# A change to a kernel

A Trainium2 kernel in raw Bass. Each change is traced through the code before it is run; then its result is given, and at the end why.

## The inputs

From the reference program:

~~~python
D_MODEL = 1024
BATCH = 1
SEQ = 1024
DEPTH = 2
N_META = 16
N_A_LAYERS = DEPTH // 2
N_B_LAYERS = DEPTH - N_A_LAYERS
SSM_GROUP = 16
SSM_GROUPS = D_MODEL // SSM_GROUP
SSM_STATE = 64
DT_MIN = 1e-3
DT_MAX = 1e-1
HEAD_DIM = 64
N_Q_HEADS = D_MODEL // HEAD_DIM
N_KV_HEADS = 4
GQA_GROUP = N_Q_HEADS // N_KV_HEADS
KV_DIM = N_KV_HEADS * HEAD_DIM
WINDOW = 128
BLOCK = 128
PAD_FRONT = BLOCK - N_META
NEG = -1e30
N_EXPERT_GROUPS = 4
EXPERTS_PER_GROUP = 8
N_EXPERTS = N_EXPERT_GROUPS * EXPERTS_PER_GROUP
TOP_K = 2
D_EXPERT = D_MODEL // 2
MOE_BLOCK = 128
RMS_EPS = 1e-6
kernel_name = 'yoco_s5_swa_sink_hier_moe'
F32 = jnp.float32
_drawn_inputs = setup_inputs
def setup_inputs(seed: int = 0) -> dict:
    key = jax.random.key(seed)
    ks = iter(jax.random.split(key, 40))
    nrm = lambda shape, s: jax.random.normal(next(ks), shape, F32) * s
    G, P, C = SSM_GROUPS, SSM_STATE, SSM_GROUP
    a_im0 = jnp.pi * jnp.arange(P, dtype=F32)
    return {
        'x': nrm((BATCH, SEQ, D_MODEL), 1.0),
        'meta_tokens': nrm((N_META, D_MODEL), 1.0),
        'norm_mix': 1.0 + nrm((DEPTH, D_MODEL), 0.02),
        'norm_ffn': 1.0 + nrm((DEPTH, D_MODEL), 0.02),
        'norm_kv': 1.0 + nrm((D_MODEL,), 0.02),
        'norm_final': 1.0 + nrm((D_MODEL,), 0.02),
        'ssm_a_re': -0.5 * jnp.exp(nrm((N_A_LAYERS, G, P), 0.05)),
        'ssm_a_im': a_im0 + nrm((N_A_LAYERS, G, P), 0.01),
        'ssm_log_dt': jax.random.uniform(next(ks), (N_A_LAYERS, G), F32,
                                         minval=math.log(DT_MIN), maxval=math.log(DT_MAX)),
        'ssm_b_re': nrm((N_A_LAYERS, G, P, C), (2 * C) ** -0.5),
        'ssm_b_im': nrm((N_A_LAYERS, G, P, C), (2 * C) ** -0.5),
        'ssm_c_re': nrm((N_A_LAYERS, G, C, P), P ** -0.5),
        'ssm_c_im': nrm((N_A_LAYERS, G, C, P), P ** -0.5),
        'ssm_d': nrm((N_A_LAYERS, D_MODEL), 1.0),
        'ssm_w_glu': nrm((N_A_LAYERS, D_MODEL, 2 * D_MODEL), D_MODEL ** -0.5),
        'w_kv': nrm((D_MODEL, 2 * KV_DIM), D_MODEL ** -0.5),
        'b_kv': nrm((2 * KV_DIM,), 0.01),
        'w_q': nrm((N_B_LAYERS, D_MODEL, D_MODEL), D_MODEL ** -0.5),
        'b_q': nrm((N_B_LAYERS, D_MODEL), 0.01),
        'attn_sinks': nrm((N_B_LAYERS, N_Q_HEADS), 1.0),
        'w_o': nrm((N_B_LAYERS, D_MODEL, D_MODEL), D_MODEL ** -0.5),
        'b_o': nrm((N_B_LAYERS, D_MODEL), 0.01),
        'moe_w_grp': nrm((DEPTH, D_MODEL, N_EXPERT_GROUPS), D_MODEL ** -0.5),
        'moe_b_grp': nrm((DEPTH, N_EXPERT_GROUPS), 0.01),
        'moe_w_exp': nrm((DEPTH, D_MODEL, N_EXPERTS), D_MODEL ** -0.5),
        'moe_b_exp': nrm((DEPTH, N_EXPERTS), 0.01),
        'moe_w_gate': nrm((DEPTH, N_EXPERTS, D_MODEL, D_EXPERT), D_MODEL ** -0.5),
        'moe_w_up': nrm((DEPTH, N_EXPERTS, D_MODEL, D_EXPERT), D_MODEL ** -0.5),
        'moe_w_down': nrm((DEPTH, N_EXPERTS, D_EXPERT, D_MODEL), D_EXPERT ** -0.5),
    }
def setup_inputs(seed=0):
    import zlib
    import numpy as np
    out = dict(_drawn_inputs(seed))
    spreads = {}
    factors = {'norm_kv': 3.253,
     'norm_final': 7.325,
     'ssm_a_re': 39.04,
     'b_q': 6.917,
     'attn_sinks': 5.462,
     'b_kv': 6.367,
     'b_o': 5.643}
    for name, (base, spread) in spreads.items():
        noise = np.random.default_rng([zlib.crc32(name.encode()), seed]).standard_normal(out[name].shape)
        drawn = base * np.exp(spread * noise) if base else spread * noise
        out[name] = __import__('jax').numpy.asarray(drawn.astype(out[name].dtype))
    for name, factor in factors.items():
        out[name] = (out[name] * factor).astype(out[name].dtype)
    return out
~~~

## The kernel

This version passes the check below. Parts that the changes do not touch are left out, as marked.

~~~python
import math
from contextlib import ExitStack
import numpy as np
import concourse.bass as bass
from concourse import mybir
F32 = mybir.dt.float32
F32R = mybir.dt.float32r
I32 = mybir.dt.int32
U32 = mybir.dt.uint32
ALU = mybir.AluOpType
ACT = mybir.ActivationFunctionType
AX = mybir.AxisListType
D = 1024
SEQ = 1024
N_META = 16
T_ALL = SEQ + N_META
P = 128
DC = D // P
XT = SEQ // P
# ... lines 20 to 22 left out
S = 64
# ... lines 24 to 35 left out
def tile_rows(i):
    return P if i < XT else N_META
def tile_chunk0(i):
    return N_META // L + i * (P // L) if i < XT else 0
# ... lines 40 to 44 left out
    def sem(name):
        sems.append(nc.alloc_semaphore(name=prefix + name))
        return sems[-1]
    ctx.callback(clear)
    return sem
def make_identity(nc, pool, ident, sem):
    nc.gpsimd.memset(ident[:], 0.0).then_inc(sem, 1)
    pool.wait_ge(sem, 1)
    nc.gpsimd.affine_select(out=ident[:], in_=ident[:], compare_op=ALU.not_equal, fill=1.0, base=0,
                            pattern=[[-1, P]], channel_multiplier=1).then_inc(sem, 1)
def phase_ssm(nc, t):
    NT = XT + 1
# ... lines 57 to 61 left out
    with ExitStack() as ctx:
        def sb(name, shape, dt=F32):
            return ctx.enter_context(nc.sbuf_tensor("ssm_" + name, shape, dt))
        sem = semaphore_source(nc, ctx, "ssm_")
        ident = sb("ident", [P, P])
# ... lines 67 to 117 left out
        ident_step, consts_set, pads_set, pool_step, dve_step = (
            sem(x) for x in ("ident_step", "consts_set", "pads_set", "pool_step", "dve_step"))
# ... lines 120 to 140 left out
        def _(sp):
# ... lines 142 to 144 left out
            sp.dma_start(gmix, t["norm_mix"][0].partition_broadcast(P)).then_inc(gmix_in, 16)
# ... lines 146 to 156 left out
            sp.dma_start(dcol[:, :], t["ssm_d"][0].rearrange("(g c) -> c g", c=C),
                         allow_slow_non_contiguous=True).then_inc(b_in, 16)
            for i in range(2, NT):
                sp.wait_ge(xn_done, i - 1)
                src = t["x"][0, i * P:(i + 1) * P, :] if i < XT else t["meta_tokens"]
# ... lines 162 to 198 left out
        def _(pool):
            nc.gpsimd.memset(mhalf[:], -0.5).then_inc(consts_set, 1)
            nc.gpsimd.memset(halfpi[:], math.pi / 2).then_inc(consts_set, 1)
            make_identity(nc, pool, ident, ident_step)
# ... lines 203 to 296 left out
        def _(dve):
            steps = [0]
            def link(ins):
                ins.then_inc(dve_step, 1)
                steps[0] += 1
                dve.wait_ge(dve_step, steps[0])
# ... lines 303 to 407 left out
            link(V.tensor_tensor(dd, ident[0:C, 0:C].unsqueeze(1).to_broadcast([C, G, C]),
# ... lines 409 to 472 left out
        def _(pe):
            T = nc.tensor
            pe.wait_ge(ident_step, 2)
            pe.wait_ge(c_in, 16 * 16)
            for part in range(2):
                for q in range(4):
                    last = T.transpose(psr[:, part, q * P:(q + 1) * P], c_raw[:, part, q, :], ident[:])
            last.then_inc(ct_done, 1)
            pe.wait_ge(aq_ready, 1)
            for q in range(4):
                last = T.transpose(psr[:, 2, q * J:(q + 1) * J], lam[:, 12 + q, :], ident[0:J, 0:J])
            last.then_inc(aq_t, 1)
            for i in range(NT):
# ... lines 486 to 489 left out
                for c in range(DC):
                    last = T.transpose(pst[:, i % 2, c * P:c * P + n], xn[0:n, i % 2, c * P:(c + 1) * P],
                                       ident[0:n, 0:n])
# ... lines 493 to 496 left out
            for j in range(J + 1):
                if j < J:
                    if j >= 2:
                        pe.wait_ge(vt_done, j - 1)
                    for q, v in enumerate((v_re, v_im)):
                        last = T.transpose(pst[:, j % 2, q * P:(q + 1) * P],
                                           v[:, j].rearrange("p k c -> p (k c)"), ident[:])
                    last.then_inc(vt_mm, 1)
                if j >= 1:
# ... lines 506 to 509 left out
                    for r in range(2):
                        for q in range(2):
                            last = T.matmul(psr[r * S:(r + 1) * S, 2 + i % 2, q * NCH:(q + 1) * NCH],
# ... lines 513 to 518 left out
            for q in range(NH):
# ... lines 520 to 522 left out
                for gi in range(4):
                    j = 4 * (q // 2) + gi
                    T.matmul(psr[0:C, q % 4, gi * P:(gi + 1) * P], bb_st[:, r, j, :],
                             (ca_re, ca_ni)[r][:, j, 0:L, :].rearrange("p k c -> p (k c)"),
                             start=True, stop=False)
                    last = T.matmul(psr[0:C, q % 4, gi * P:gi * P + C], ident[0:C, 0:C], dd[:, 2 * j + r, :],
# ... lines 529 to 532 left out
            for y in range(NY):
                if y >= 4:
                    pe.wait_ge(z_done, y - 3)
                for k, g in enumerate(y_groups(y)):
                    r, j = g % 2, g // 2
                    out = psr[:, y % 4, k * NCH:(k + 1) * NCH]
                    T.matmul(out, tm[:, g, :], uc[:, g, :], start=True, stop=False)
                    last = T.matmul(out, (ca_re, ca_ni)[r][:, j, 1:, :].rearrange("p k c -> p (k c)"),
                                    st4[:, r, j, 0:NCH], start=False, stop=True)
                last.then_inc(y_mm, 1)
def phase_glu(nc, t):
    NT = XT + 1
# ... lines 545 to 549 left out
    with ExitStack() as ctx:
        def sb(name, shape, dt=F32):
            return ctx.enter_context(nc.sbuf_tensor("glu_" + name, shape, dt))
        sem = semaphore_source(nc, ctx, "glu_")
# ... lines 554 to 567 left out
        def _(sp):
# ... lines 569 to 578 left out
            for i in range(NT):
                n = tile_rows(i)
                src = t["x"][0, i * P:(i + 1) * P, :] if i < XT else t["meta_tokens"]
# ... lines 582 to 618 left out
                    V.tensor_tensor(w_lo[:, q % 2, cs, :], w_raw[:, half].rearrange("p c v m -> p c (v m)"),
                                    w_hi[:, q % 2, cs, :].bitcast(F32), ALU.subtract).then_inc(w_lo_done, 1)
            for c in range(DC):
                dve.wait_ge(z_hi_done, c + 1)
                V.tensor_tensor(z_lo[:, c, :].rearrange("p (n s) -> p n s", s=L),
                                z_raw[:, c % 2].rearrange("p s n -> p n s"),
                                z_hi[:, c, :].bitcast(F32).rearrange("p (n s) -> p n s", s=L),
                                ALU.subtract).then_inc(z_lo_done, 1)
                if c == 1:
                    split_w(0)
            dve.wait_ge(h_in, 16 * NT)
            for q in range(NQ):
                if q + 1 < NQ:
                    split_w(q + 1)
                for i in range(NT):
                    k, n = q * NT + i, tile_rows(i)
                    dve.wait_ge(sig_done, k + 1)
                    if k >= 2:
                        dve.wait_ge(h_done, k - 1)
                    V.tensor_tensor(val[0:n, k % 2, :], acc[0:n, k % BANKS, 0:QW], sig[0:n, k % 2, :],
                                    ALU.mult).then_inc(val_done, 1)
                    dve.wait_ge(val_done, k + 1)
                    hq = h[0:n, i, q * QW:(q + 1) * QW]
                    V.tensor_tensor(hq, hq, val[0:n, k % 2, :], ALU.add).then_inc(h_done, 1)
        @block.tensor
        def _(pe):
            def products(q, i, c):
                n = tile_rows(i)
                pos = N_META + i * P if i < XT else 0
                out = acc[0:n, (q * NT + i) % BANKS, :]
                zh, zl = z_hi[:, c, pos:pos + n], z_lo[:, c, pos:pos + n]
                wh, wl = w_hi[:, q % 2, c, :], w_lo[:, q % 2, c, :]
                nc.tensor.matmul(out, zh, wh, start=(c == 0), stop=False)
                nc.tensor.matmul(out, zl, wh, start=False, stop=False)
                return nc.tensor.matmul(out, zh, wl, start=False, stop=(c == DC - 1))
            for c in range(DC):
                pe.wait_ge(z_lo_done, c + 1)
                pe.wait_ge(w_lo_done, 2 * c // DC + 1)
                for i in range(BANKS):
                    last = products(0, i, c)
                    if c == DC - 1:
                        last.then_inc(acc_done, 1)
            for q in range(NQ):
                pe.wait_ge(w_lo_done, 2 * (q + 1))
                for i in range(BANKS if q == 0 else 0, NT):
                    k = q * NT + i
                    if k >= BANKS:
                        pe.wait_ge(val_done, k - BANKS + 1)
                    for c in range(DC):
                        last = products(q, i, c)
                    last.then_inc(acc_done, 1)
# ... lines 670 to 675 stand in the diff
NO_TOKEN = 8192
def phase_moe(nc, t, layer, out=None):
    NT = XT + 1 if layer == 0 else XT
    last_layer = out is not None
    KC = DC // 2
    FW = FC // 2
    COLS = RT * N_EXP
    ROWS = SEQ + (N_META if layer == 0 else 0)
    XB = 3
    NB = 6
    h = t["h"]
    xn_dram, y_dram = t[f"xn_dram{layer}"], t[f"y_dram{layer}"]
    w_gate = t["moe_w_gate"][layer].rearrange("e (p c) f -> e p c f", c=DC)
    w_up = t["moe_w_up"][layer].rearrange("e (p c) f -> e p c f", c=DC)
    w_down = t["moe_w_down"][layer].rearrange("e (p c) d -> e p c d", c=FC)
    with ExitStack() as ctx:
        def sb(name, shape, dt=F32):
            return ctx.enter_context(nc.sbuf_tensor(f"moe{layer}_{name}", shape, dt))
        def ps(name, banks):
            return ctx.enter_context(nc.psum_tensor(f"moe{layer}_{name}", [P, banks * 512], F32))
        sem = semaphore_source(nc, ctx, f"moe{layer}_")
        ident = sb("ident", [P, P])
        ones = sb("ones", [P, P])
        tri = sb("tri", [P, P])
        mhalf = sb("mhalf", [P, 1])
        work = sb("work", [P, 6 * D])
        xn = work[:, 0:XB * D].rearrange("p (b d) -> p b d", b=XB)
        gain = work[:, 3 * D:4 * D]
# ... lines 704 to 711 stand in the diff
        gates = sb("gates", [P, 2, NT])
        w4, ohg, eg = (sb(x, [P, NT, N_GRP]) for x in ("w4", "ohg", "eg"))
        w8, sel, oh1, oh2 = (sb(x, [P, NT, E_GRP]) for x in ("w8", "sel", "oh1", "oh2"))
        big = sb("big", [P, NT, N_EXP])
        msk = sb("msk", [P, 2, NT, N_EXP])
        msum = sb("msum", [P, NT, N_EXP])
        pfx = sb("pfx", [P, NT, N_EXP])
        cum = sb("cum", [P, NT, N_EXP])
        ge = sb("ge", [P, NT, RT - 1])
        ohr = sb("ohr", [P, NT, RT])
        oh_slot = sb("oh_slot", [P, 4, P])
        iota_i = sb("iota_i", [P, COLS], I32)
        iota_p1 = sb("iota_p1", [P, 1])
        desc = sb("desc", [P, E_GRP])
        thr = sb("thr", [P, RT - 1])
        iota_r = sb("iota_r", [P, RT])
        iota_m = sb("iota_m", [P, P])
        iota_c = sb("iota_c", [P, COLS])
        code = sb("code", [P, 2, NT])
        act_f = sb("act_f", [P, COLS - N_EXP])
        act_p = sb("act_p", [P, COLS - N_EXP])
        act_o = sb("act_o", [P, COLS - N_EXP])
        ones_r = sb("ones_r", [P, COLS - N_EXP])
        over = sb("over", [P, 2])
        slot_f = sb("slot_f", [P, COLS])
        idx_out = sb("idx_out", [P, COLS], I32)
        idx_in = sb("idx_in", [P, COLS], I32)
        tile_col = sb("tile_col", [1, 2 * N_EXP], I32)
        tile_exp = sb("tile_exp", [1, 2 * N_EXP], I32)
        n_more = sb("n_more", [1, 1], I32)
        raw = sb("raw", [P, 6, KC * F])
        hi, lo = (sb(x, [P, 3, KC * F], F32R) for x in ("hi", "lo"))
        gi = sb("gi", [P, 1], I32)
        unit = sb("unit", [P, 2])
        si = sb("si", [P, 1], I32)
        xg = sb("xg", [P, D])
# ... lines 748 to 765 stand in the diff
        hi_done, lo_done, w_used = (sem(x) for x in ("hi_done", "lo_done", "w_used"))
        ix_step, xg_in, xt_mm, xt_hi, xt_lo, silu_done, hid_done, ht_mm, ht_hi, ht_lo, y_done, y_out = (
            sem(x) for x in ("ix_step", "xg_in", "xt_mm", "xt_hi", "xt_lo", "silu_done", "hid_done",
                             "ht_mm", "ht_hi", "ht_lo", "y_done", "y_out"))
        yc_in = [sem(f"yc_in{b}") for b in range(NB)]
        y_free, h_new, fin_sq, fin_rstd, fin_done, out_done = (
            sem(x) for x in ("y_free", "h_new", "fin_sq", "fin_rstd", "fin_done", "out_done"))
        yc = raw[:, :, :].rearrange("p k (c d) -> p k c d", c=2)
        EARLY = (5, 6, 7)
        def first_pieces(k):
# ... lines 776 to 781 stand in the diff
            def load(k, expert):
                if k < 4:
                    src = (w_gate, w_up)[k // 2][expert][:, KC * (k % 2):KC * (k % 2 + 1), :]
                else:
                    src = w_down[expert][:, FW * (k - 4):FW * (k - 3), :]
                sp.dma_start(raw[:, k, :].rearrange("p (c f) -> p c f", c=KC if k < 4 else FW),
                             src).then_inc(raw_in[k], 16)
            sp.dma_start(gain, t["norm_ffn"][layer].partition_broadcast(P)).then_inc(gain_in, 16)
            sp.dma_start(w_rt[:, :, 0:N_GRP],
# ... lines 791 to 798 stand in the diff
                if i < NB:
                    load(i, 0)
            for k in range(4):
                sp.wait_ge(lo_done, first_pieces(k) + 1)
                load(k, 1)
            sp.wait_ge(list_ready, 1)
            n_q = sp.value_load(n_more[0:1, 0:1], min_val=0, max_val=N_EXP) + N_EXP
            def load_of(k, tile, number):
                expert = sp.value_load(tile_exp[0:1, bass.ds(tile, 1)], min_val=0, max_val=N_EXP - 1)
                for i, kk in enumerate(k):
                    sp.wait_ge(lo_done, number + (i - NB + 1))
                    sp.wait_ge(list_ready, 1)
                    src_e = bass.ds(expert, 1)
                    if kk < 4:
                        src = (w_gate, w_up)[kk // 2][src_e][:, :, KC * (kk % 2):KC * (kk % 2 + 1), :]
                    else:
                        src = w_down[src_e][:, :, FW * (kk - 4):FW * (kk - 3), :]
                    sp.dma_start(raw[:, kk, :].rearrange("p (c f) -> p c f", c=KC if kk < 4 else FW),
                                 src.rearrange("o p c f -> (o p) c f")).then_inc(raw_in[kk], 16)
            with sp.Fori(2, n_q) as e:
                load_of(range(4), e, e * 6)
                load_of(range(4, 6), e - 1, e * 6 + 4)
            load_of(range(4, 6), n_q - 1, n_q * 6 + 4)
            if last_layer:
                sp.dma_start(gain, t["norm_final"].partition_broadcast(P)).then_inc(gain_in, 16)
            sp.wait_ge(y_free, n_q + 1)
            for i in range(NT):
                if i >= NB:
                    sp.wait_ge(h_new, 2 * (i - NB + 1))
                sp.dma_start(yc[0:rows(i), i % NB],
                             y_dram[2 * i * P:2 * (i * P + rows(i)), :].rearrange("(p k) d -> p k d", k=2)
                             ).then_inc(yc_in[i % NB], 16)
            if last_layer:
                for i in range(NT):
                    sp.wait_ge(fin_done, i + 1)
                    sp.dma_start(out[0, i * P:(i + 1) * P, :], h[:, i, :]).then_inc(out_done, 16)
                sp.wait_ge(out_done, 16 * NT)
            for b in range(XB):
                sp.wait_ge(xn_out[b], 16 * ((NT + XB - 1 - b) // XB))
        @block.gpsimd
        def _(pool):
            G_ = nc.gpsimd
            G_.memset(y[:, 0:1], 0.0).then_inc(y_free, 1)
            G_.memset(mhalf[:], -0.5).then_inc(consts_set, 1)
            make_identity(nc, pool, ident, ident_step)
            G_.memset(ones[:], 1.0).then_inc(consts_set, 1)
            G_.memset(ones_r[:], 1.0).then_inc(consts_set, 1)
            pool.wait_ge(consts_set, 2)
            G_.affine_select(out=tri[:], in_=ones[:], compare_op=ALU.is_gt, fill=0.0, base=0,
                             pattern=[[1, P]], channel_multiplier=-1).then_inc(consts_set, 1)
            n_pool = [0]
            def link(ins):
                ins.then_inc(pool_step, 1)
                n_pool[0] += 1
                pool.wait_ge(pool_step, n_pool[0])
# ... lines 854 to 869 left out
            for i in range(NT):
                pool.wait_ge(squares_done, i + 1)
                s_i, r_i = ss[0:rows(i), i:i + 1], rstd[0:rows(i), i:i + 1]
                link(G_.tensor_scalar(s_i, s_i, 1.0 / D, EPS, ALU.mult, ALU.add))
                G_.tensor_tensor(r_i, s_i, mhalf[0:rows(i), :], ALU.pow).then_inc(rstd_done, 1)
# ... lines 875 to 919 left out
        def _(act):
            A = nc.scalar
            def squares(i):
                if i:
                    act.wait_ge(squares_done, i)
                A.activation(xg[0:rows(i)], h[0:rows(i), i, :], ACT.Square,
                             accum_out=ss[0:rows(i), i:i + 1]).then_inc(squares_done, 1)
            squares(0)
            for i in range(NT):
                if i + 1 < NT:
                    squares(i + 1)
                act.wait_ge(xt_mm_r, i + 1)
                if i >= 2:
                    act.wait_ge(lg_mm, i - 1)
                n = rows(i)
                A.copy(xt_r[:, i % 2, :, 0:n],
                       ps_r[i % 2].rearrange("p (c m) -> p c m", c=DC)[:, :, 0:n]).then_inc(xt_cp_r, 1)
# ... lines 937 to 940 left out
            act.wait_ge(exp_ready, 1)
            A.activation(eg[:, :, :], eg[:, :, :], ACT.Exp).then_inc(exp_done, 1)
            act.wait_ge(exp_ready, 2)
            A.activation(col["e2"][:, :], col["e2"][:, :], ACT.Exp).then_inc(exp_done, 1)
# ... lines 945 to 955 left out
            def silu_of(e):
                act.wait_ge(w_used, 4 if isinstance(e, int) and e == 0 else e * 6 + 2)
                A.activation(silu[:, :], ps_g[:, :], ACT.Silu).then_inc(silu_done, 1)
            def hidden_hi_part(e):
                act.wait_ge(ht_mm, e + 1)
                A.copy(h_hi[:, :, :].rearrange("p c m -> p (c m)"), ps_ht[:, :]).then_inc(ht_hi, 1)
            def store_y(e, used):
                act.wait_ge(w_used, used)
                act.wait_ge(y_free, e + 1)
                A.copy(y[:, :], ps_y[:, :]).then_inc(y_done, 1)
            x_hi_part(0)
            split_hi(first_pieces(3), 3, 16)
            silu_of(0)
            x_hi_part(1)
            for k in range(3):
                split_hi(6 + k, k, 32)
            hidden_hi_part(0)
            with act.Fori(1, n_q - 1) as e:
                split_hi(e * 6 + 3, 3, e * 16 + 16)
                split_hi(e * 6 + 4, 4, e * 16)
                act.wait_ge(hid_done, e)
                silu_of(e)
                split_hi(e * 6 + 5, 5, e * 16)
                x_hi_part(e + 1)
                for k in range(3):
                    split_hi(e * 6 + 6 + k, k, e * 16 + 32)
                hidden_hi_part(e)
                store_y(e - 1, e * 6 + 6)
            split_hi(n_q * 6 - 3, 3, n_q * 16)
            split_hi(n_q * 6 - 2, 4, n_q * 16 - 16)
            act.wait_ge(hid_done, n_q - 1)
            silu_of(n_q - 1)
            split_hi(n_q * 6 - 1, 5, n_q * 16 - 16)
            for k in range(2):
                act.wait_ge(raw_in[4 + k], n_q * 16)
                act.wait_ge(w_used, n_q * 6 + k - 2)
                A.copy(hi[:, k, :], raw[:, 4 + k, :]).then_inc(hi_done, 1)
            hidden_hi_part(n_q - 1)
            store_y(n_q - 2, n_q * 6)
            store_y(n_q - 1, n_q * 6 + 2)
            if last_layer:
                for i in range(NT):
                    act.wait_ge(h_new, 2 * (i + 1))
                    if i:
                        act.wait_ge(fin_sq, i)
                    A.activation(xg[:, :], h[:, i, :], ACT.Square, accum_out=ss[:, i:i + 1]).then_inc(fin_sq, 1)
        @block.vector
        def _(dve):
            V = nc.vector
            n_dve = [0]
            def link(ins):
                ins.then_inc(dve_step, 1)
# ... lines 1008 to 1020 stand in the diff
                V.tensor_tensor(lo[:, n % 3, :], raw[:, k, :], hi[:, n % 3, :].bitcast(F32),
                                ALU.subtract).then_inc(lo_done, 3 if k == 0 else 1)
            for i in range(NT):
                n = rows(i)
                dve.wait_ge(rstd_done, i + 1)
                if i >= XB:
                    dve.wait_ge(xt_mm_r, i - XB + 1)
                    dve.wait_ge(xn_out[i % XB], 16 * (i // XB))
                V.scalar_tensor_tensor(xn[0:n, i % XB, :], h[0:n, i, :], rstd[0:n, i:i + 1], gain[0:n, :],
                                       ALU.mult, ALU.mult).then_inc(xn_done, 1)
                if i >= 2:
                    logits(i - 2)
                if i - 1 in EARLY:
                    first_lo(EARLY.index(i - 1))
            if NT - 1 in EARLY:
                first_lo(EARLY.index(NT - 1))
            logits(NT - 2)
            logits(NT - 1)
            dve.wait_ge(lg_done, NT)
            dve.wait_ge(iotas_set, 1)
            def over_last(x, n):
                return x.unsqueeze(2).to_broadcast([P, NT, n])
            def first_max(values, n, top, weights, onehot):
                link(V.reduce_max(top, values, AX.X))
                link(V.tensor_tensor(weights, values, over_last(top, n), ALU.is_equal))
                link(V.tensor_tensor(weights, weights,
                                     desc[:, E_GRP - n:].unsqueeze(1).to_broadcast([P, NT, n]), ALU.mult))
                link(V.reduce_max(col["mw"][:, :], weights, AX.X))
                link(V.tensor_tensor(onehot, weights, over_last(col["mw"][:, :], n), ALU.is_equal))
            lg_g = lg[:, :, 0:N_GRP]
            first_max(lg_g, N_GRP, col["gmax"][:, :], w4[:, :, :], ohg[:, :, :])
            V.tensor_tensor(eg[:, :, :], lg_g, over_last(col["gmax"][:, :], N_GRP), ALU.subtract).then_inc(exp_ready, 1)
            big4 = big[:, :, :].rearrange("p i (g e) -> p i g e", g=N_GRP)
            link(V.tensor_tensor(big4, lg[:, :, N_GRP:].rearrange("p i (g e) -> p i g e", g=N_GRP),
                                 ohg[:, :, :].unsqueeze(3).to_broadcast([P, NT, N_GRP, E_GRP]), ALU.mult))
            link(V.tensor_reduce(sel[:, :, :], big4.rearrange("p i g e -> p i e g"), AX.X, ALU.add))
            first_max(sel[:, :, :], E_GRP, col["m1"][:, :], w8[:, :, :], oh1[:, :, :])
            link(V.scalar_tensor_tensor(sel[:, :, :], oh1[:, :, :], -1e30, sel[:, :, :], ALU.mult, ALU.add))
            first_max(sel[:, :, :], E_GRP, col["m2"][:, :], w8[:, :, :], oh2[:, :, :])
            V.tensor_tensor(col["e2"][:, :], col["m2"][:, :], col["m1"][:, :], ALU.subtract).then_inc(exp_ready, 1)
            if NT > XT:
                link(V.tensor_scalar(col["tmpc"][:, 0:1], iota_p1[:, :], float(N_META), None, ALU.is_le))
                link(V.tensor_scalar(ohg[:, XT, :], ohg[:, XT, :], col["tmpc"][:, 0:1], None, ALU.mult))
            g_b = ohg[:, :, :].unsqueeze(3).to_broadcast([P, NT, N_GRP, E_GRP])
            for k, oh in enumerate((oh1, oh2)):
                link(V.tensor_tensor(msk[:, k].rearrange("p i (g e) -> p i g e", g=N_GRP), g_b,
                                     oh[:, :, :].unsqueeze(2).to_broadcast([P, NT, N_GRP, E_GRP]), ALU.mult))
            V.tensor_tensor(msum[:, :, :], msk[:, 0], msk[:, 1], ALU.add).then_inc(mask_ready, 1)
            dve.wait_ge(exp_done, 2)
            link(V.reduce_sum(col["pg"][:, :], eg[:, :, :], AX.X))
# ... lines 1071 to 1075 left out
            dve.wait_ge(pfx_mm, 1)
            link(V.tensor_copy(cum[:, :, :].rearrange("p i e -> p (i e)"), ps_m[:, 0:NT * N_EXP]))
# ... lines 1078 to 1116 left out
            link(V.tensor_scalar(slot_f[:, :], ps_g[:, 0:COLS], 0.0, float(NO_TOKEN), ALU.is_equal, ALU.mult))
            link(V.scalar_tensor_tensor(idx_out[:, :], ps_g[:, 0:COLS], -1.0, slot_f[:, :], ALU.add, ALU.add))
# ... lines 1119 to 1134 left out
            def hidden(e):
                dve.wait_ge(silu_done, e + 1)
                dve.wait_ge(w_used, 6 if isinstance(e, int) and e == 0 else e * 6 + 4)
                V.tensor_tensor(hid[:, :], ps_u[:, :], silu[:, :], ALU.mult).then_inc(hid_done, 1)
            def hidden_lo_part(e):
                dve.wait_ge(ht_hi, e + 1)
                V.tensor_tensor(h_lo[:, :, :].rearrange("p c m -> p (c m)"), ps_ht[:, :],
                                h_hi[:, :, :].bitcast(F32).rearrange("p c m -> p (c m)"),
                                ALU.subtract).then_inc(ht_lo, 1)
            x_lo_part(0)
            split_lo(first_pieces(3), 3, first_pieces(3) % 3)
            x_lo_part(1)
            hidden(0)
            for k in range(3):
                split_lo(6 + k, k, k)
            hidden_lo_part(0)
            with dve.Fori(1, n_q - 1) as e:
                for k in (3, 4, 5):
                    split_lo(e * 6 + k, k, k % 3)
                x_lo_part(e + 1)
                dve.wait_ge(ht_mm, e)
                hidden(e)
                for k in range(3):
                    split_lo(e * 6 + 6 + k, k, k)
                hidden_lo_part(e)
            for k in (3, 4, 5):
                split_lo(n_q * 6 - 6 + k, k, k % 3)
            dve.wait_ge(ht_mm, n_q - 1)
            hidden(n_q - 1)
            for k in range(2):
                split_lo(n_q * 6 + k, 4 + k, k)
            hidden_lo_part(n_q - 1)
            def final_scale(i):
                if i == 0:
                    dve.wait_ge(gain_in, 32)
                dve.wait_ge(fin_rstd, i + 1)
                V.scalar_tensor_tensor(h[:, i, :], h[:, i, :], rstd[:, i:i + 1], gain, ALU.mult,
                                       ALU.mult).then_inc(fin_done, 1)
            for i in range(NT):
                n = rows(i)
                dve.wait_ge(yc_in[i % NB], 16 * (i // NB + 1))
                for k in range(2):
                    V.scalar_tensor_tensor(h[0:n, i, :], yc[0:n, i % NB, k, :], gates[0:n, k, i:i + 1],
                                           h[0:n, i, :], ALU.mult, ALU.add).then_inc(h_new, 1)
                    dve.wait_ge(h_new, 2 * i + k + 1)
                if last_layer and i >= 2:
                    final_scale(i - 2)
            if last_layer:
                for i in range(NT - 2, NT):
                    final_scale(i)
        @block.tensor
        def _(pe):
            T = nc.tensor
            pe.wait_ge(ident_step, 2)
            pe.wait_ge(rt_in, 32)
# ... lines 1190 to 1201 stand in the diff
                if i >= 2:
                    pe.wait_ge(xt_cp_r, i - 1)
                for c in range(DC):
                    last = T.transpose(ps_r[i % 2][:, c * P:c * P + n],
                                       xn[0:n, i % XB, :].rearrange("p (m c) -> p c m", c=DC)[:, c, :],
                                       ident[0:n, 0:n])
# ... lines 1208 to 1217 stand in the diff
            for m in range(2 * NT):
                i, k = m % NT, m // NT
                pe.wait_ge(oh_done, m + 1)
                T.matmul(ps_g[:, 0:COLS], oh_slot[:, m % 4, :], vk[:, k, i].rearrange("p r e -> p (r e)"),
                         start=(m == 0), stop=(m == 2 * NT - 1)).then_inc(slot_mm, 1)
            pe.wait_ge(over_ready, 1)
            T.transpose(ps_ht[0:1, 0:P], over[:, 0:1], ident[:])
            T.transpose(ps_ht[0:1, P:2 * P], over[:, 1:2], ident[:]).then_inc(over_t, 1)
            pe.wait_ge(list_ready, 1)
            n_q = pe.value_load(n_more[0:1, 0:1], min_val=0, max_val=N_EXP) + N_EXP
            def transpose_x(e):
                pe.wait_ge(xg_in, e * 16 + 16)
                for c in range(DC):
                    last = T.transpose(ps_xt[:, c * P:(c + 1) * P],
                                       xg[:, :].rearrange("p (m c) -> p c m", c=DC)[:, c, :], ident[:])
                last.then_inc(xt_mm, 1)
            def transpose_hidden(e):
                pe.wait_ge(hid_done, e + 1)
                for c in range(FC):
                    last = T.transpose(ps_ht[:, c * P:(c + 1) * P],
                                       hid[:, :].rearrange("p (m c) -> p c m", c=FC)[:, c, :], ident[:])
                last.then_inc(ht_mm, 1)
            def products(out, x_h, x_l, w_h, w_l, first, final):
                T.matmul(out, x_h, w_h, start=first, stop=False)
                T.matmul(out, x_l, w_h, start=False, stop=False)
                return T.matmul(out, x_h, w_l, start=False, stop=final)
            def gate_up(e, number, slots):
                pe.wait_ge(xt_lo, e + 1)
                for k in range(4):
                    pe.wait_ge(lo_done, number(k) + 1)
                    dst = ps_g if k < 2 else ps_u
                    for c in range(KC):
                        cc = KC * (k % 2) + c
                        last = products(dst[:, :], x_hi[:, cc, :], x_lo[:, cc, :],
                                        hi[:, slots[k], c * F:(c + 1) * F], lo[:, slots[k], c * F:(c + 1) * F],
                                        cc == 0, cc == DC - 1)
                    last.then_inc(w_used, 3 if isinstance(number(k), int) and number(k) == 2 else 1)
            def down(e, number, slots=(1, 2)):
                pe.wait_ge(ht_lo, e + 1)
                for k in range(2):
                    pe.wait_ge(lo_done, number(k) + 1)
                    s = slots[k]
                    for c in range(FW):
                        cc = FW * k + c
                        for half in range(2):
                            w = slice(c * D + 512 * half, c * D + 512 * half + 512)
                            last = products(ps_y[:, 512 * half:512 * half + 512], h_hi[:, cc, :], h_lo[:, cc, :],
                                            hi[:, s, w], lo[:, s, w], cc == 0, cc == FC - 1)
                    last.then_inc(w_used, 1)
            transpose_x(0)
# ... lines 1268 to 1280 left out
DH = 64
# ... lines 1282 to 1287 left out
TOK = XT * P + N_META
def phase_project(nc, t):
    NT = XT + 1
# ... lines 1291 to 1295 left out
    with ExitStack() as ctx:
        def sb(name, shape, dt=F32):
            return ctx.enter_context(nc.sbuf_tensor("prj_" + name, shape, dt))
        sem = semaphore_source(nc, ctx, "prj_")
        ident = sb("ident", [P, P])
# ... lines 1301 to 1321 left out
        def jobs(n):
            if n < K_P:
                return [(0, 512), (512, 512), (XT * P, N_META)]
# ... lines 1325 to 1331 left out
        def _(sp):
# ... lines 1333 to 1339 left out
            sp.dma_start(bk[:, :], t["b_kv"][0:KV].rearrange("(c p) -> p c", p=P),
                         allow_slow_non_contiguous=True).then_inc(bias_in, 16)
            sp.dma_start(bq[:, :], t["b_q"][0].rearrange("(c p) -> p c", p=P),
                         allow_slow_non_contiguous=True).then_inc(bias_in, 16)
            sp.dma_start(bv[:, :], t["b_kv"][KV:].partition_broadcast(P)).then_inc(bias_in, 16)
# ... lines 1345 to 1355 left out
        def _(pool):
            nc.gpsimd.memset(mhalf[:], -0.5).then_inc(const_set, 1)
            make_identity(nc, pool, ident, ident_step)
# ... lines 1359 to 1401 left out
        def _(dve):
# ... lines 1403 to 1426 left out
            for n in range(NP):
# ... lines 1428 to 1430 left out
                for at, m in jobs(n):
                    dve.wait_ge(acc_done, k + 1)
                    a = acc[:, k % 4, :]
                    if n < K_P:
                        for r in range(2):
                            rows = slice(r * DH, (r + 1) * DH)
                            last = V.tensor_scalar(k_t[rows, 2 * n + r, at:at + m], a[rows, 0:m],
                                                   bk[rows, n:n + 1], None, ALU.add)
                    elif n < V_P:
                        last = V.tensor_tensor(v_sb[0:m, at // P, :], a[0:m, 0:KV], bv[0:m, :], ALU.add)
                    else:
                        last = V.tensor_scalar(q_t[:, n - V_P, at:at + m], a[:, 0:m], bq[:, n - V_P:n - V_P + 1],
# ... lines 1443 to 1448 left out
        def _(pe):
            T = nc.tensor
            pe.wait_ge(ident_step, 2)
            for i in range(NT):
# ... lines 1453 to 1456 left out
                for c in range(DC):
                    last = T.transpose(ps_x[:, i % 2, c * P:c * P + n],
                                       xn[0:n, i % 2, :].rearrange("p (m c) -> p c m", c=DC)[:, c, :],
                                       ident[0:n, 0:n])
# ... lines 1461 to 1463 left out
            for n in range(NP):
                pe.wait_ge(w_lo_done, n + 1)
                for at, m in jobs(n):
                    if k >= 4:
                        pe.wait_ge(acc_free, k - 3)
                    for c in range(DC):
                        xh, xl = x_hi[:, c, at:at + m], x_lo[:, c, at:at + m]
# ... lines 1471 to 1477 left out
                        for s, (stationary, moving) in enumerate(pairs):
                            last = T.matmul(out, stationary, moving, start=(c == 0 and s == 0),
# ... lines 1480 to 1482 left out
def phase_attend(nc, t):
    H2 = 2
    NS = XT * DC
    h, q_t, k_t, v_sb = t["h"], t["q_t"], t["k_t"], t["v_sb"]
    with ExitStack() as ctx:
        def sb(name, shape, dt=F32):
            return ctx.enter_context(nc.sbuf_tensor("att_" + name, shape, dt))
        def ps(name, shape):
            return ctx.enter_context(nc.psum_tensor("att_" + name, shape, F32))
        sem = semaphore_source(nc, ctx, "att_")
        ident = sb("ident", [P, P])
# ... lines 1494 to 1514 left out
        sc_mm, sm_done, nm_done, exp_done, rinv_done, norm_done, pt_mm, pt_done, pv_mm, o_hi_done, o_lo_done, y_mm, h_done = (
            sem(x) for x in ("sc_mm", "sm_done", "nm_done", "exp_done", "rinv_done", "norm_done", "pt_mm",
# ... lines 1517 to 1519 left out
        def y_bank(i, half):
            return ps_s[:, 0, :] if (i, half) == (XT - 1, 1) else ps_y[:, :]
        block = ctx.enter_context(nc.Block())
        @block.sync
        def _(sp):
            sp.dma_start(sinks[:, :], t["attn_sinks"][0].partition_broadcast(P)).then_inc(small_in, 16)
            sp.dma_start(b_o[:, :], t["b_o"][0].partition_broadcast(P)).then_inc(bo_in, 16)
# ... lines 1527 to 1531 left out
        def _(pool):
            make_identity(nc, pool, ident, ident_step)
# ... lines 1534 to 1543 left out
            for s in range(NS):
                c, i = s % DC, s // DC
                if s >= 2:
                    pool.wait_ge(exp_done, 2 * (s - 1))
# ... lines 1548 to 1553 left out
        def _(act):
            A = nc.scalar
            def exps(s):
# ... lines 1557 to 1559 left out
                for r in range(2):
                    A.activation(pr[:, s % 2, r, 0:1 + width(s)], sm[:, s % 2, r, 0:1 + width(s)], ACT.Exp,
                                 bias=nm[:, s % 2, r:r + 1],
                                 accum_out=rs[:, s % 2, r:r + 1]).then_inc(exp_done, 1)
# ... lines 1564 to 1589 left out
        def _(dve):
            V = nc.vector
            def scores(s):
                dve.wait_ge(sc_mm, s + 1)
                if s >= 2:
                    dve.wait_ge(exp_done, 2 * (s - 1))
# ... lines 1596 to 1602 left out
            def normalize(s):
                dve.wait_ge(exp_done, 2 * (s + 1))
# ... lines 1605 to 1638 left out
            add_projection(XT - 2, 1)
            o_lo_part(NS - 1)
            for half in range(2):
                add_projection(XT - 1, half)
        @block.tensor
        def _(pe):
            T = nc.tensor
            def scores(s):
# ... lines 1647 to 1652 left out
                for out, rows in zip(outs, halves):
                    T.matmul(out[:, N_META:N_META + w], q_t[rows, c, i * P:(i + 1) * P], k_t[rows, c // 2, lo:lo + w],
                             start=True, stop=True)
                for out, rows in zip(outs, halves):
                    last = T.matmul(out[:, 0:N_META], q_t[rows, c, i * P:(i + 1) * P], k_t[rows, c // 2, XT * P:TOK],
                                    start=True, stop=True)
                last.then_inc(sc_mm, 1)
            def transpose_weights(s):
# ... lines 1661 to 1665 left out
                for r in range(H2):
                    p = pr[:, s % 2, r, :]
                    T.transpose(ps_t[:, r, 0:P], p[:, own:own + P], ident[:])
                    if i:
                        T.transpose(ps_t[:, r, P:2 * P], p[:, 1 + N_META:1 + N_META + P], ident[:])
                    last = T.transpose(ps_t[0:N_META, r, 2 * P:3 * P], p[:, 1:1 + N_META], ident[:])
                last.then_inc(pt_mm, 1)
            def outputs(s):
# ... lines 1674 to 1680 left out
                for r in range(H2):
                    T.matmul(outs[r], v_sb[:, i, vc], w[r][:, 0:P], start=True, stop=False)
                if i:
                    for r in range(H2):
                        T.matmul(outs[r], v_sb[:, i - 1, vc], w[r][:, P:2 * P], start=False, stop=False)
                for r in range(H2):
                    last = T.matmul(outs[r], v_sb[0:N_META, XT, vc], w[r][0:N_META, 2 * P:], start=False, stop=True)
                last.then_inc(pv_mm, 1)
            def project(i, half, cs):
# ... lines 1690 to 1692 left out
                if cs[0] == 0 and 2 * i + half and (i, half) != (XT - 1, 1):
                    pe.wait_ge(h_done, 2 * i + half)
                y = y_bank(i, half)
                for c in cs:
                    oh, ol = o_hi[:, i % 2, c, :], o_lo[:, i % 2, c, :]
                    wh, wl = (w[:, c, 512 * half:512 * half + 512] for w in (wo_hi, wo_lo))
                    T.matmul(y, oh, wh, start=(c == 0), stop=False)
                    T.matmul(y, ol, wh, start=False, stop=False)
                    last = T.matmul(y, oh, wl, start=False, stop=(c == DC - 1))
# ... lines 1702 to 1716 left out
            for half in range(2):
                project(XT - 1, half, range(DC))
def program(nc, arrays):
# ... lines 1720 to 1726 left out
    with ExitStack() as ctx:
        t["h"] = ctx.enter_context(nc.sbuf_tensor("h", [P, XT + 1, D], F32))
        phase_glu(nc, t)
        phase_moe(nc, t, 0)
        with ExitStack() as att:
            t["q_t"] = att.enter_context(nc.sbuf_tensor("q_t", [P, DC, SEQ], F32))
            t["k_t"] = att.enter_context(nc.sbuf_tensor("k_t", [P, N_KV, TOK], F32))
            t["v_sb"] = att.enter_context(nc.sbuf_tensor("v_sb", [P, XT + 1, KV], F32))
# ... lines 1735 to 1745 left out
~~~

## The check

Each version is built for the chip and then run in the instruction-level simulator with its race detector on. The run must end, and the outputs must be finite and agree with the reference within bounds. A version can fail by a data race, a semaphore race, a deadlock, NaN or inf, wrong values, a read of memory that it has not written, or a refusal by the build. The simulator fills memory that was never written with NaN and refuses most reads of bytes that still belong to an earlier tile.

## Change 1, to the kernel above

~~~diff
--- before.py
+++ after.py
@@ -670,6 +670,7 @@
 N_GRP = 4
 E_GRP = 8
 N_EXP = N_GRP * E_GRP
+N_LG = N_GRP + N_EXP
 F = D // 2
 FC = F // P
 RT = -(-T_ALL // P)
@@ -704,8 +705,7 @@
         xt_r = work[:, 4 * D:6 * D].rearrange("p (b c m) -> p b c m", b=2, c=DC)
         vk = work[:, 0:2 * NT * COLS].rearrange("p (k i r e) -> p k i r e", k=2, i=NT, e=N_EXP)
         w_rt = sb("w_rt", [P, DC, N_GRP + N_EXP])
-        b_rt = sb("b_rt", [P, N_GRP + N_EXP])
-        lg = sb("lg", [P, NT, N_GRP + N_EXP])
+        b_rt = sb("b_rt", [N_LG, 1])
         ss = sb("ss", [P, NT])
         rstd = sb("rstd", [P, NT])
         col = {x: sb(x, [P, NT]) for x in ("gmax", "mw", "pg", "m1", "m2", "e2", "pos", "rt", "tmpc", "jpos1", "jpos2")}
@@ -748,18 +748,21 @@
         x_hi, x_lo = (sb(f"x_{x}", [P, DC, P], F32R) for x in ("hi", "lo"))
         silu = sb("silu", [P, F])
         hid = sb("hid", [P, F])
+        lg_t = hid[0:N_LG, :].rearrange("n (b m) -> n b m", m=P)
         h_hi, h_lo = (sb(f"h_{x}", [P, FC, P], F32R) for x in ("hi", "lo"))
         y = sb("y", [P, D])
         ps_g, ps_u, ps_ht, ps_m = ps("ps_g", 1), ps("ps_u", 1), ps("ps_ht", 1), ps("ps_m", 1)
         ps_y, ps_xt = ps("ps_y", 2), ps("ps_xt", 2)
         ps_r = (ps_xt, ps_y)
+        ps_lg = (ps_m, ps_g)
+        lg = ps_u[:, 0:NT * N_LG].rearrange("p (i n) -> p i n", n=N_LG)
         ident_step, consts_set, rt_in, b_rt_in, gain_in, squares_done, pool_step, rstd_done, xn_done = (
             sem(x) for x in ("ident_step", "consts_set", "rt_in", "b_rt_in", "gain_in", "squares_done",
                              "pool_step", "rstd_done", "xn_done"))
         xn_out = [sem(f"xn_out{b}") for b in range(XB)]
-        xt_mm_r, xt_cp_r, lg_mm, lg_done, exp_ready, exp_done, dve_step, mask_ready, pfx_mm = (
-            sem(x) for x in ("xt_mm_r", "xt_cp_r", "lg_mm", "lg_done", "exp_ready", "exp_done", "dve_step",
-                             "mask_ready", "pfx_mm"))
+        xt_mm_r, xt_cp_r, lg_mm, lg_biased, lg_done, exp_ready, exp_done, dve_step, mask_ready, pfx_mm = (
+            sem(x) for x in ("xt_mm_r", "xt_cp_r", "lg_mm", "lg_biased", "lg_done", "exp_ready", "exp_done",
+                             "dve_step", "mask_ready", "pfx_mm"))
         iotas_set, oh_done, slot_mm, over_ready, over_t, list_ready = (
             sem(x) for x in ("iotas_set", "oh_done", "slot_mm", "over_ready", "over_t", "list_ready"))
         raw_in = [sem(f"raw_in{k}") for k in range(6)]
@@ -776,6 +779,8 @@
             return 2 + k
         def rows(i):
             return tile_rows(i)
+        def lg_buffer(i):
+            return i % 3 if i < XT else 3
         block = ctx.enter_context(nc.Block())
         @block.sync
         def _(sp):
@@ -791,8 +796,10 @@
                          t["moe_w_grp"][layer].rearrange("(p c) n -> p c n", c=DC)).then_inc(rt_in, 16)
             sp.dma_start(w_rt[:, :, N_GRP:],
                          t["moe_w_exp"][layer].rearrange("(p c) n -> p c n", c=DC)).then_inc(rt_in, 16)
-            sp.dma_start(b_rt[:, 0:N_GRP], t["moe_b_grp"][layer].partition_broadcast(P)).then_inc(b_rt_in, 16)
-            sp.dma_start(b_rt[:, N_GRP:], t["moe_b_exp"][layer].partition_broadcast(P)).then_inc(b_rt_in, 16)
+            sp.dma_start(b_rt[0:N_GRP, :], t["moe_b_grp"][layer].rearrange("(n o) -> n o", o=1),
+                         allow_slow_non_contiguous=True).then_inc(b_rt_in, 16)
+            sp.dma_start(b_rt[N_GRP:, :], t["moe_b_exp"][layer].rearrange("(n o) -> n o", o=1),
+                         allow_slow_non_contiguous=True).then_inc(b_rt_in, 16)
             for i in range(NT):
                 sp.wait_ge(xn_done, i + 1)
                 sp.dma_start(xn_dram[i * P:i * P + rows(i), :], xn[0:rows(i), i % XB, :]).then_inc(xn_out[i % XB], 16)
@@ -1008,13 +1015,15 @@
                 n_dve[0] += 1
                 dve.wait_ge(dve_step, n_dve[0])
             if NT > XT:
-                link(V.memset(lg[:, XT, :], 0.0))
+                link(V.memset(lg_t[:, lg_buffer(XT), :], 0.0))
             dve.wait_ge(gain_in, 16)
             dve.wait_ge(b_rt_in, 32)
             def logits(i):
                 dve.wait_ge(lg_mm, i + 1)
-                V.tensor_tensor(lg[0:rows(i), i, :], ps_m[0:rows(i), 0:N_GRP + N_EXP], b_rt[0:rows(i), :],
-                                ALU.add).then_inc(lg_done, 1)
+                if 3 <= i < XT:
+                    dve.wait_ge(lg_done, i - 2)
+                V.tensor_scalar(lg_t[:, lg_buffer(i), 0:rows(i)], ps_lg[i % 2][0:N_LG, 0:rows(i)], b_rt[:, 0:1], None,
+                                ALU.add).then_inc(lg_biased, 1)
             def first_lo(k):
                 n = first_pieces(k)
                 dve.wait_ge(hi_done, n + 1)
@@ -1190,12 +1199,15 @@
             def tile_logits(i):
                 n = rows(i)
                 pe.wait_ge(xt_cp_r, i + 1)
-                if i:
-                    pe.wait_ge(lg_done, i)
+                if i >= 2:
+                    pe.wait_ge(lg_biased, i - 1)
                 for c in range(DC):
-                    last = T.matmul(ps_m[0:n, 0:N_GRP + N_EXP], xt_r[:, i % 2, c, 0:n], w_rt[:, c, :],
+                    last = T.matmul(ps_lg[i % 2][0:N_LG, 0:n], w_rt[:, c, :], xt_r[:, i % 2, c, 0:n],
                                     start=(c == 0), stop=(c == DC - 1))
                 last.then_inc(lg_mm, 1)
+            def turn_logits(i):
+                pe.wait_ge(lg_biased, i + 1)
+                T.transpose(lg[:, i, :], lg_t[:, lg_buffer(i), :], ident[0:N_LG, 0:N_LG]).then_inc(lg_done, 1)
             for i in range(NT):
                 n = rows(i)
                 pe.wait_ge(xn_done, i + 1)
@@ -1208,10 +1220,13 @@
                 last.then_inc(xt_mm_r, 1)
                 if i >= 1:
                     tile_logits(i - 1)
+                if i >= 2:
+                    turn_logits(i - 2)
             tile_logits(NT - 1)
+            turn_logits(NT - 2)
+            turn_logits(NT - 1)
             pe.wait_ge(mask_ready, 1)
             pe.wait_ge(consts_set, 4)
-            pe.wait_ge(lg_done, NT)
             m2 = msum[:, :, :].rearrange("p i e -> p (i e)")
             T.matmul(ps_ht[:, 0:NT * N_EXP], tri[:], m2, start=True, stop=True)
             T.matmul(ps_m[:, 0:NT * N_EXP], ones[:], m2, start=True, stop=True).then_inc(pfx_mm, 1)
~~~

### Trace

1. Hunks in order.
- `N_LG` = 36.
- SBUF `lg` removed; `b_rt` becomes [36, 1].
- `lg_t` is a [36, 4, 128] view of `hid`; `ps_lg = (ps_m, ps_g)`; `lg` becomes `ps_u[:, 0:NT*36]` in PSUM; new semaphore `lg_biased`.
- `lg_buffer(i)`: i % 3, or 3 for the meta tile.
- The bias DMAs write columns into partitions 0:4 and 4:36, +16 each on `b_rt_in`.
- DVE: the memset moves to `lg_t[:, 3, :]`; `logits(i)` adds the bias from `ps_lg[i % 2]` into `lg_t` and increments `lg_biased`.
- PE: `tile_logits` swaps operands and waits on `lg_biased`; new `turn_logits` transposes into `lg` and increments `lg_done`.
- PE: `turn_logits(i - 2)` enters the loop, with two tail calls; `pe.wait_ge(lg_done, NT)` is removed.

2. Shapes and legality. F = 512, so `hid[0:36, :]` gives b = 4 and buffers 0..3 fit. `lg` spans 9·36 = 324 columns, within one 512-column bank. Matmul: stationary `w_rt[:, c, :]` is [128, 36], moving is [128, n], output [36, n]. The transpose takes [36, 128] with `ident[0:36, 0:36]` and writes [128, 36] fp32. The `tensor_scalar` has one PSUM input and an SBUF pointer scalar, all from partition 0. The readers of `lg` are `reduce_max(top, values)`, `tensor_tensor(weights, values, over_last(top))`, the `eg` subtract and the `big4` multiply. Each has one PSUM tensor input, the other being `col[...]` or `ohg` in SBUF; the Trainium skill's "PSUM — Partial Sum Buffer" allows VectorE at most one. Every operand is legal.

3. Unwritten bytes. The transpose reads all 128 columns of its buffer. Tiles 0..7 write `0:rows(i)` = 128. Tile 8 in layer 0 writes 16 columns of buffer 3, and the memset zeroes that buffer before, under `link`. All of `lg[:, i, :]` is then written by the transposes. `b_rt` is covered by `b_rt_in >= 32`, both DMAs in full. No unwritten read.

4. Instruction orders for NT = 9. Write T(i) for the x transposes, L for `tile_logits`, U for `turn_logits`, X for the `xn` op, B for `logits`, C for the ACT copy.
- PE: T0; T1 L0; T2 L1 U0; T3 L2 U1; ... T8 L7 U6; L8 U7 U8.
- DVE: X0; X1; X2 B0; X3 B1; ... X8 B6; B7; B8, with `first_lo` after B4, B5, B6.
- ACT: squares, C0, C1, ...; C(i) waits `xt_mm_r >= i+1` and, for i >= 2, `lg_mm >= i-1`.

5. Does U0 close a cycle? U0 waits `lg_biased >= 1`, which is B0. B0 follows X2 and waits `lg_mm >= 1`, which is L0, in PE trip 1. X2 needs only `rstd_done >= 3`. U0 is met.
U1 in PE trip 3 needs B1, after X3. X3 waits `xt_mm_r >= 1` (T0) and `xn_out[0] >= 16`, which SP issues after `xn_done >= 1`. B1 needs L1, in trip 2. L2 waits `lg_biased >= 1` and `xt_cp_r >= 3`; C2 needs T2 and L0.
Middle, trip 5: T5 L4 U3. U3 needs B3, after X5, which waits `xt_mm_r >= 3`. B3 waits `lg_mm >= 4` (L3, trip 4) and `lg_done >= 1` (U0, trip 2). All earlier on PE.
Tail: U7 needs B7, which needs L7 and `lg_done >= 5` (U4). B8 needs L8, issued before U7, and i = 8 skips the `lg_done` wait. In general B(i) needs L(i), U(i-3) and T(i-1) at most, all ahead of U(i). For NT = 8 the same holds with B6, B7 in the tail.

6. `first_lo` sits on DVE after B4 and waits on `hi_done`; B5, and so U5, T8 and L8, stand behind it. The ACT lines for the early `hi_done` increments (937 to 940) are left out. By the printed DVE pattern `i - 1 in EARLY`, `first_lo(0)` follows X6. L5 is in PE trip 6 and needs C5 and B3; T6 needs X6; T7 follows U4, which needs B4. So C5, C6 (T6, L4) and C7 (T7, L5, X7) are the cases. X7 follows `first_lo(0)` unchanged. For `first_lo(1)`, after X7 and B5: C6 is free, and C7 needs T7, behind U4 only. For `first_lo(2)`, after X8 and B6: C8 needs T8, behind U5, which needs B5, already done. The new waits put no C behind a later `first_lo`.

7. Reuse of `ps_lg` banks. L(i) overwrites the bank B(i-2) read: `pe.wait_ge(lg_biased, i - 1)` counts B0..B(i-2). For L2 that is 1, for L8 it is 7. L(i+1) writes the other bank while B(i) reads. B(i) waits `lg_mm >= i+1`, attached to the last matmul. Each group opens with `start=(c == 0)`. Closed.

8. Reuse of `lg_t`. B3 rewrites buffer 0, read by U0: waits `lg_done >= 1`. B7 rewrites buffer 1, read by U4: waits `lg_done >= 5`. The same wait orders B(i) behind B(i-3), since U(i-3) waited on it. B8 follows the linked memset, and U8 waits `lg_biased >= 9`. `lg_done` comes from PE only and `lg_biased` from DVE only, each by 1 in order, so no wait is ambiguous.

9. Bank `ps_u`. Nine transposes write disjoint columns without accumulating, and DVE first reads after `dve.wait_ge(lg_done, NT)`, so no read overlaps a write. The last DVE read is the linked `big4` multiply; the unlinked `eg` subtract precedes it on the in-order queue, and its `exp_ready` increment returns through `exp_done >= 2`. The next PE write of `ps_u` is in `gate_up`, after `pe.wait_ge(mask_ready, 1)` and `list_ready`. `mask_ready` fires on the `msum` add, issued after those links. Ordered.

10. Removed `pe.wait_ge(lg_done, NT)`. It guarded the `ps_m` prefix matmul against the bias read. The last `ps_m` read is B8 (B6 in layer 1), and U(NT-1) waits `lg_biased >= NT` before it. The slot matmuls into `ps_g` come later on PE, behind the same wait. The guard survives in a new form.

11. `hid` as `lg_t`. `hidden(0)` writes `hid` on DVE long after `dve.wait_ge(lg_done, NT)`, so U8's read is complete. The view is of the same tensor. Any use of `hid`, `ps_u` or `ps_g` in left-out lines 1078 to 1134 is not visible beyond the `ps_g` reads, which follow the slot matmuls.

12. Neighbours and values. B(i) follows X(i+2) on DVE with no shared bytes. U(i) follows L(i+1) on PE in another bank. `out[n, m] = sum_p w_rt[p, c, n] * xt_r[p, c, m]` is the old logit transposed, plus `b_rt[n]` per partition, groups first, then experts. Meta rows 16..127 stay 0 as before.

13. Weighing. No fault certain or possible emerged from the printed lines. The riskiest new access is the rewrite of `lg_t` buffer i % 3 against the transpose reading it, closed by `dve.wait_ge(lg_done, i - 2)`; next is the prefix matmul into `ps_m`, closed by `pe.wait_ge(lg_biased, i + 1)` in the last `turn_logits`. The remaining risk lies in the left-out ACT lines of step 6 and a build refusal of the 36-wide forms. The version is expected to pass.

Verdict before the run: it passes the check (chance of passing: 85 in 100).

### Result

The version passed the check. It also gave the right result on a Trainium2 chip.

## Why change 1 passed

A near version failed with a data race:

~~~text
PsumBankConflict: PSUM bank conflict (core 0): DVE READ(moe0_ps_m) and the earlier PE WRITE(moe0_ps_m) both use PSUM bank 3, partitions 0-31, and nothing orders them: the earlier instruction is PE instruction #1434 and engine DVE is only synchronized with PE instructions through #1420.
Prior Instruction I-4323 :  PE Matmult out=[dt.float32@moe0_ps_m_set+128:[[512, 36], [1, 128]]] in=[dt.float32@moe0_work_set+5760:[[6144, 128], [1, 128]], dt.float32@moe0_w_rt_set+180:[[288, 128], [1, 36]]] start_tensor_calc=False stop_tensor_calc=False tile_size=(128, 64) tile_position=(0, 0) 
[cut]
~~~

From that version to this one:

~~~diff
--- before.py
+++ after.py
@@ -755,4 +755,5 @@
         ps_y, ps_xt = ps("ps_y", 2), ps("ps_xt", 2)
         ps_r = (ps_xt, ps_y)
+        ps_lg = (ps_m, ps_g)
         lg = ps_u[:, 0:NT * N_LG].rearrange("p (i n) -> p i n", n=N_LG)
         ident_step, consts_set, rt_in, b_rt_in, gain_in, squares_done, pool_step, rstd_done, xn_done = (
@@ -1020,8 +1021,7 @@
             def logits(i):
                 dve.wait_ge(lg_mm, i + 1)
-                at = P * (i % 2)
                 if 3 <= i < XT:
                     dve.wait_ge(lg_done, i - 2)
-                V.tensor_scalar(lg_t[:, lg_buffer(i), 0:rows(i)], ps_m[0:N_LG, at:at + rows(i)], b_rt[:, 0:1], None,
+                V.tensor_scalar(lg_t[:, lg_buffer(i), 0:rows(i)], ps_lg[i % 2][0:N_LG, 0:rows(i)], b_rt[:, 0:1], None,
                                 ALU.add).then_inc(lg_biased, 1)
             def first_lo(k):
@@ -1202,7 +1202,6 @@
                 if i >= 2:
                     pe.wait_ge(lg_biased, i - 1)
-                at = P * (i % 2)
                 for c in range(DC):
-                    last = T.matmul(ps_m[0:N_LG, at:at + n], w_rt[:, c, :], xt_r[:, i % 2, c, 0:n],
+                    last = T.matmul(ps_lg[i % 2][0:N_LG, 0:n], w_rt[:, c, :], xt_r[:, i % 2, c, 0:n],
                                     start=(c == 0), stop=(c == DC - 1))
                 last.then_inc(lg_mm, 1)
~~~

The weakest place is the hand-over of the logit accumulator from PE to DVE. With `if i >= 2: pe.wait_ge(lg_biased, i - 1)`, `tile_logits(i + 1)` waits only for the bias read of tile i − 1, so it may run while `logits(i)` reads. The line `ps_lg = (ps_m, ps_g)`, indexed by `i % 2`, puts these two accesses in different banks.

The near version kept those waits but used `ps_m[0:N_LG, at:at + n]` with `at = P * (i % 2)`: columns 0:128 and 128:256 of one bank. Its message names a DVE read of `moe0_ps_m` and a PE write at `moe0_ps_m_set+128`, bank 3, partitions 0-31, with nothing ordering them. The write is an odd tile's matmul, with `moe0_w_rt_set+180` giving c = 5 (5·36). The pair is likely `tile_logits(1)` against `logits(0)`, which waits only for `lg_mm >= 1`.

The rule comes from the message and from the Trainium skill, "PSUM — Partial Sum Buffer": two engines on one bank × quadrant collide even at disjoint columns, with an error and wrong reads. The near version on a chip: not run. In the kernel before the change, `pe.wait_ge(lg_done, i)` made each `ps_m` group wait for the previous read.

The trace in hindsight. Step 7 decided it: "L(i+1) writes the other bank while B(i) reads" is the fact the near version lacked. Steps 8 to 10 closed `lg_t`, `ps_u` and the removed `lg_done` wait.

The bound in step 5 holds: "B(i) needs L(i), U(i-3) and T(i-1) at most". B(i) follows X(i+2), whose wait is `xt_mm_r >= i + 2 - XB + 1 = i`, so T(i-1) is right for that wait. T(i+1), which PE issues before L(i) inside the loop, is already covered by naming L(i), and all of these stand ahead of U(i).

Steps 6 and 11 rested on left-out lines. The pass settles both doubts, and the doubt about a build refusal of the 36-wide forms.

To carry over. When a change loosens a PE wait so that the next matmul group may overlap the DVE read of the previous one, check that the two buffers are different PSUM banks (or quadrants), not different columns of one bank.
